# A change to a kernel

A Trainium2 kernel in Tile. Each change is traced through the code before it is run; then its result is given, and at the end why.

## The inputs

From the reference program:

~~~python
D_MODEL = 1024
BATCH = 1
SEQ = 128
DEPTH = 1
DEC_BATCH = 1
DEC_SEQ = 1024
PAST_LEN = 128
GRID_W = 64
HEAD_DIM = 64
D_A = D_MODEL
N_HEADS_A = D_A // HEAD_DIM
D_B = D_MODEL // 2
POOL_WINDOWS = (2, 4, 8, 16)
POOL_GROUPS = 4
POOL_GROUP_DIM = D_B // POOL_GROUPS
LORA_W = 64
LORA_A = 64
LORA_G = 128
D_FF = 2816
N_MOD = 9
SHIFT_W = 3 * D_A + 2 * LORA_W + 2 * LORA_A + LORA_G
MIX_IN = SHIFT_W + D_B + 2 * D_MODEL
ALPHA = (2 * DEPTH) ** 0.25
BETA = (8 * DEPTH) ** -0.25
LN_EPS = 1e-5
GN_EPS = 64e-5
kernel_name = 'hybrid_rwkv7_pool_diffusion_step'
_drawn_inputs = setup_inputs
def setup_inputs(seed: int = 0) -> dict:
    key = jax.random.key(seed)
    ks = jax.random.split(key, 32)
    f32 = jnp.float32
    nrm = lambda k, shape, scale: jax.random.normal(k, shape, f32) * scale
    return {
        'x_prompt': nrm(ks[0], (BATCH, SEQ, D_MODEL), 1.0),
        'x_sample': nrm(ks[1], (DEC_BATCH, DEC_SEQ, D_MODEL), 1.0),
        'c': nrm(ks[2], (DEC_BATCH, D_MODEL), 1.0),
        'state_rwkv': nrm(ks[3], (DEC_BATCH, DEPTH, 2, N_HEADS_A, HEAD_DIM, HEAD_DIM), 0.5),
        'c_ctx': nrm(ks[4], (D_MODEL,), 1.0),
        'w_mod': nrm(ks[5], (DEPTH, D_MODEL, N_MOD * D_MODEL), D_MODEL ** -0.5),
        'b_mod': nrm(ks[6], (DEPTH, N_MOD * D_MODEL), 0.01),
        'ln_g': 1.0 + nrm(ks[7], (DEPTH, 3, D_MODEL), 0.05),
        'ln_b': nrm(ks[8], (DEPTH, 3, D_MODEL), 0.02),
        'ffn_in': nrm(ks[9], (DEPTH, 2, D_MODEL, 2 * D_FF), D_MODEL ** -0.5),
        'ffn_out': nrm(ks[10], (DEPTH, 2, D_FF, D_MODEL), BETA * D_FF ** -0.5),
        'w_mix_in': nrm(ks[11], (DEPTH, D_MODEL, MIX_IN), D_MODEL ** -0.5),
        'mu_shift': jax.random.uniform(ks[12], (DEPTH, SHIFT_W), f32),
        'w0': nrm(ks[13], (DEPTH, 2, D_A), 0.5),
        'w_up': nrm(ks[14], (DEPTH, 2, LORA_W, D_A), LORA_W ** -0.5),
        'a0': nrm(ks[15], (DEPTH, 2, D_A), 0.5),
        'a_up': nrm(ks[16], (DEPTH, 2, LORA_A, D_A), LORA_A ** -0.5),
        'g_up': nrm(ks[17], (DEPTH, LORA_G, D_A), LORA_G ** -0.5),
        'k_k': 0.85 + nrm(ks[18], (DEPTH, D_A), 0.05),
        'k_a': 1.0 + nrm(ks[19], (DEPTH, D_A), 0.05),
        'r_k': nrm(ks[20], (DEPTH, N_HEADS_A, HEAD_DIM), 0.1),
        'lnx_g': 1.0 + nrm(ks[21], (DEPTH, D_A), 0.05),
        'lnx_b': nrm(ks[22], (DEPTH, D_A), 0.02),
        'w_o_rwkv': nrm(ks[23], (DEPTH, D_A, D_MODEL), BETA * D_A ** -0.5),
        'w_pool': nrm(ks[24], (DEPTH, POOL_GROUPS, POOL_GROUP_DIM, POOL_GROUP_DIM), POOL_GROUP_DIM ** -0.5),
        'pool_scale': 1.0 + nrm(ks[25], (DEPTH, D_B), 0.05),
        'w_o_pool': nrm(ks[26], (DEPTH, D_B, D_MODEL), BETA * D_B ** -0.5),
        'w_out': nrm(ks[27], (DEPTH, D_MODEL, D_MODEL), BETA * D_MODEL ** -0.5),
    }
def setup_inputs(seed=0):
    import zlib
    import numpy as np
    out = dict(_drawn_inputs(seed))
    spreads = {}
    factors = {'state_rwkv': 8.0, 'b_mod': 3.043, 'lnx_g': 25.742, 'lnx_b': 64.0, 'pool_scale': 8.0}
    for name, (base, spread) in spreads.items():
        noise = np.random.default_rng([zlib.crc32(name.encode()), seed]).standard_normal(out[name].shape)
        drawn = base * np.exp(spread * noise) if base else spread * noise
        out[name] = __import__('jax').numpy.asarray(drawn.astype(out[name].dtype))
    for name, factor in factors.items():
        out[name] = (out[name] * factor).astype(out[name].dtype)
    return out
~~~

## The kernel

This version passes the check below. Parts that the changes do not touch are left out, as marked.

~~~python
import math
from contextlib import ExitStack
import concourse.bass as bass
import concourse.tile as tile
from concourse import mybir
from concourse._compat import with_exitstack
F32 = mybir.dt.float32
F32R = mybir.dt.float32r
AF = mybir.ActivationFunctionType
ALU = mybir.AluOpType
AX = mybir.AxisListType
PSUM = bass.MemoryType.PSUM
DRAM = bass.MemoryType.DRAM
P = 128
TAIL = 4
MODS = 3
# ... lines 17 to 23 stand in the diff
KT = 8
# ... lines 25 to 30 stand in the diff
NFF = 22
H = 16
NP = 8
NSHIFT = 27
ALPHA = 2.0 ** 0.25
LN_EPS = 1e-5
GN_EPS = 64e-5
# ... lines 38 to 48 left out
def tile_step(ctx: ExitStack, tc: tile.TileContext, I: dict, O: dict):
    nc = tc.nc
    V, A, G, S, PE = nc.vector, nc.scalar, nc.gpsimd, nc.sync, nc.tensor
    cpool = ctx.enter_context(tc.tile_pool(name="cpool", bufs=1))
    dram = ctx.enter_context(tc.tile_pool(name="scr", bufs=1, space=DRAM))
# ... lines 54 to 57 left out
    ident, ones, bd = cst[:, 0, :], cst[:, 1, :], cst[:, 2, :]
    eps_ln = cpool.tile([P, 1], F32, name="eps_ln")
    G.memset(eps_ln, LN_EPS)
    half = cpool.tile([P, 8], F32, name="half")
    G.memset(half, -0.5)
    lna = cpool.tile([P, 2, 16], F32, name="lna")
    for i, nm in enumerate(("ln_g", "ln_b")):
# ... lines 65 to 68 left out
    V.tensor_scalar(hb0, par[:, PO["w0"]:PO["w0"] + 32], 0.5, None, ALU.mult)
    oka = cpool.tile([P, 8], F32, name="oka")
    V.tensor_scalar(oka, par[:, PO["k_a"]:PO["k_a"] + 8], -1.0, 1.0, ALU.mult, ALU.add)
    def pcol(name, i):
        return par[:, PO[name] + i:PO[name] + i + 1]
    def mcol(i, kt, seg):
        return mod[:, i * 8 + kt, seg:seg + 1]
    x1_d = [dram.tile([P, KT, BN], F32, name=f"x1_{b}") for b in range(NB)]
# ... lines 77 to 79 left out
    gab_d = [[dram.tile([P, 2, BN], F32, name=f"gab_{n}_{b}") for b in range(NB)] for n in range(8)]
    y_d = [[[dram.tile([P, 512], F32, name=f"y_{d}_{hb}_{t}") for t in range(9)] for hb in range(2)] for d in range(2)]
    yn_d = [[dram.tile([P, 4, BN], F32, name=f"yn_{hb}_{b}") for b in range(NB)] for hb in range(2)]
    qd_d = [[[dram.tile([2, 4, 6, 2, 32, 32], F32, name=f"qd_{d}_{hb}_{b}") for b in range(NB)] for hb in range(2)] for d in range(2)]
    nd_d = [[[dram.tile([32, 4, 6, 2, 32], F32, name=f"nd_{d}_{hb}_{b}") for b in range(NB)] for hb in range(2)] for d in range(2)]
    wi_d = [dram.tile([P, 16, 64], F32, name=f"wi_{u}") for u in range(18)]
    h2_d = [[dram.tile([P, KT, BN], F32, name=f"h2_{b}_{i}") for i in range(2)] for b in range(NB)]
    u_d = [dram.tile([P, T], F32, name=f"u_{g}") for g in range(4)]
    pin_d = [dram.tile([P, T], F32, name=f"pin_{g}") for g in range(4)]
# ... lines 89 to 95 stand in the diff
            look = self.look if look is None else look
            while len(self.got) < min(len(self.units), i + 1 + look):
# ... lines 98 to 106 stand in the diff
                self.got.append((h, l))
            return self.got[i]
    def mm3(ps, pairs, first=True, last=True):
        n = len(pairs)
        for k, (wh, wl, xh, xl) in enumerate(pairs):
            PE.matmul(ps, wh, xh, start=first and k == 0, stop=False)
            PE.matmul(ps, wh, xl, start=False, stop=False)
            PE.matmul(ps, wl, xh, start=False, stop=last and k == n - 1)
    def w3(w, kt):
        return w[:, kt * P:(kt + 1) * P]
    def split(t, hb, lb, kt, eng):
# ... lines 118 to 133 stand in the diff
            mp = self.psum.tile([P, 512], F32, name="lnm", tag="aux")
            PE.matmul(mp[:, :BN], ones, self.sum, start=True, stop=True)
            ms = self.t("lnms")
            A.copy(ms, mp[:, :BN])
            sq = [None, None]
            for kt in range(KT):
                if kt % 2:
                    G.tensor_tensor(acc[:, kt, :], acc[:, kt, :], ms, ALU.subtract)
                else:
                    V.tensor_tensor(acc[:, kt, :], acc[:, kt, :], mp[:, :BN], ALU.subtract)
                q = self.t("lnt")
                A.activation(q, acc[:, kt, :], AF.Square)
                if kt < 2:
                    sq[kt] = q
                else:
                    V.tensor_tensor(sq[kt % 2], sq[kt % 2], q, ALU.add)
            V.tensor_tensor(sq[0], sq[0], sq[1], ALU.add)
# ... lines 151 to 161 stand in the diff
                V.tensor_tensor(a, a, rs, ALU.mult)
                if hs is not None:
                    t = self.t("lnh")
                    for s0, s1, g in SEGS[b]:
                        A.activation(t[:, s0:s1], a[:, s0:s1], AF.Identity, bias=lnh[:, li, 1, kt, g:g + 1], scale=lnh[:, li, 0, kt, g:g + 1])
                    split(t, hs[0], hs[1], kt, V if kt % 4 == 3 else G)
                    if kt % 2:
                        V.tensor_scalar(a, a, lna[:, 0, li * 8 + kt:li * 8 + kt + 1], lna[:, 1, li * 8 + kt:li * 8 + kt + 1], ALU.mult, ALU.add)
                    else:
                        A.activation(a, a, AF.Identity, bias=lna[:, 1, li * 8 + kt:li * 8 + kt + 1], scale=lna[:, 0, li * 8 + kt:li * 8 + kt + 1])
                elif kt % 2:
                    V.tensor_scalar(a, a, pcol("ln_g", li * 8 + kt), pcol("ln_b", li * 8 + kt), ALU.mult, ALU.add)
                else:
# ... lines 175 to 186 stand in the diff
            for b in bs:
                gs[j, b] = t
        def gate(j, b, pg, pu):
            sg = tpl.tile([P, BN], F32, name="sg", tag="t", bufs=nt)
            A.activation(sg, pg[:, :BN], AF.Silu)
            lastv[0] = V.tensor_tensor(sg, sg, pu[:, :BN], ALU.mult)
            sl = slice(b * BN, (b + 1) * BN)
# ... lines 194 to 199 stand in the diff
                tick()
            gate(j, b, *pp)
        def out(js, ws, b, nm=None):
            sl = slice(b * BN, (b + 1) * BN)
            for n in range(8):
                po = psum.tile([P, 512], F32, name="po", tag="mm")
                mm3(po[:, :BN], [(w3(w[0], n), w3(w[1], n), gs[j, b][0][:, sl], gs[j, b][1][:, sl]) for j, w in zip(js, ws)])
                for s0, s1, g in SEGS[b]:
                    lastv[0] = V.scalar_tensor_tensor(accs[b][:, n, s0:s1], po[:, s0:s1], modh[:, gate_i // 4, n, g:g + 1],
                                           accs[b][:, n, s0:s1], ALU.mult, ALU.add)
                if nm is not None:
                    nm.add(n)
        M = NFF - TAIL
        if lead is None:
            ops = [("g", 0, order_b[:2]), ("g", 1, order_b[:2]), ("G", 0, order_b[2:]), ("G", 1, order_b[2:])]
        else:
            ops = [("k", 0, None), ("g", 1, order_b)]
        nxt = 2
        for j in range(0, M, 2):
            if nxt < M:
                ops.append(("g", nxt, order_b))
                nxt += 1
            else:
                ops.append(("g", M, order_b[:1]))
# ... lines 224 to 238 left out
        for kind, j, _ in ops:
# ... lines 240 to 244 left out
        def emit(i):
# ... lines 246 to 259 left out
            if kind == "g":
                gtiles(j, order_b if j < M else bs)
                kept[j] = (a, c)
                for b in bs:
                    if hook is not None:
                        hook()
                    gu(j, a, c, b)
            elif kind == "o":
                for b in bs:
                    if hook is not None:
                        hook()
                    out((j, j + 1), (a, c), b)
# ... lines 272 to 279 stand in the diff
        with tc.manual_schedule(engines={PE.engine}):
            for i in range(nmain, len(ops)):
                emit(i)
# ... lines 283 to 296 stand in the diff
        m = mod[:, i * 8:i * 8 + 8, :]
        V.tensor_tensor(m, part[:, :, :, 0], part[:, :, :, 1], ALU.add)
        V.tensor_tensor(m, m, par[:, PO["b_mod"] + i * 8:PO["b_mod"] + i * 8 + 8].unsqueeze(2).broadcast_to([P, 8, 2]), ALU.add)
        if i in (4, 7):
            li = i // 3 - 1
            V.tensor_scalar(mod1, m, 1.0, None, ALU.add)
            bc = lambda nm: par[:, PO[nm] + li * 8:PO[nm] + li * 8 + 8].unsqueeze(2).broadcast_to([P, 8, 2])
            V.tensor_tensor(lnh[:, li, 0], mod1, bc("ln_g"), ALU.mult)
            V.tensor_tensor(lnh[:, li, 1], mod1, bc("ln_b"), ALU.mult)
            V.tensor_tensor(lnh[:, li, 1], lnh[:, li, 1], mod[:, i * 8 - 8:i * 8, :], ALU.add)
        if i in (2, 8):
            V.tensor_scalar(modh[:, i // 4], m, 0.5, None, ALU.mult)
        yield
    def pool(name, bufs=1, side="left", psum=False):
        kw = dict(space=PSUM) if psum else dict(side=side)
        return tc.tile_pool(name=name, bufs=bufs, reuse_waits="tile", **kw)
# ... lines 313 to 325 stand in the diff
            return w, pad, pad[:, 195:195 + 1040].rearrange("p (r c) -> p r c", c=65)
        def proj(self, it, b, hs):
            w, pad, grid = it
            ps = self.psum.tile([P, 512], F32, name="pm", tag="mm")
            gemm(ps, w, hs, b)
            if b == 0:
                A.copy(pad[:, 1:129], ps[:, 0:128])
                A.copy(grid[:, 0:4, 0:64], ps[:, 128:384].rearrange("p (r c) -> p r c", c=64))
# ... lines 334 to 346 stand in the diff
            G.tensor_tensor(sh[:, 0:128], sh[:, 0:128], pad[:, 1:129], ALU.subtract)
            G.tensor_tensor(s3, s3, grid[:, :, 0:64], ALU.subtract)
# ... lines 349 to 448 stand in the diff
            dn = {}
            for i, nm in enumerate(("w", "a")):
                dn[nm] = [mpool.tile([P, T], F32R, name=f"{nm}d{d}") for d in range(2)]
                for d in range(2):
                    S.dma_start(dn[nm][d].bitcast(F32), dn_d[2 * i + d])
            for p in range(NP):
                rkv = []
                for i in range(3):
                    t = rkv0.pop() if rkv0 else pl.tile([P, T], F32, name="rkv", tag="rkv", bufs=4)
# ... lines 458 to 466 stand in the diff
                V.tensor_copy(lwh, lw)
                V.tensor_tensor(lwl, lw, lwh.bitcast(F32), ALU.subtract)
                kkf = pl.tile([P, T], F32, name="kkf", tag="kkf", bufs=1)
                A.activation(kkf, rkv[1], AF.Copy, scale=pcol("k_k", p))
                sq = pl.tile([P, T], F32, name="sq", tag="sq", bufs=1)
                A.activation(sq, kkf, AF.Square)
                for b in range(NB):
                    sl = slice(b * BN, (b + 1) * BN)
                    ps = paux.tile([P, 512], F32, name="pn", tag="aux")
# ... lines 476 to 478 left out
                for b in range(NB):
# ... lines 480 to 493 left out
                    ps = paux.tile([P, 512], F32, name="pv", tag="aux")
# ... lines 495 to 500 left out
                    th = {}
# ... lines 502 to 504 left out
                            ps = paux.tile([P, 512], F32, name="pl", tag="aux")
# ... lines 506 to 512 left out
                    for d in range(2):
# ... lines 514 to 526 left out
                        end = cur[:, :, 63] if d == 0 else cur[:, :, 0]
# ... lines 528 to 542 left out
                    for e in range(2):
                        es = slice(e * 64, e * 64 + 64)
                        for cc in range(6):
                            for d, (ak, al, be) in enumerate(aks):
                                PE.matmul(pq[e][d * 64:d * 64 + 64, cc, :], ak[es, cc, be:be + 64], ak[es, cc, al:al + 64], start=True, stop=True)
                    Qs = pl.tile([P, 6, 2, 64], F32, name="Qs", tag="Qs", bufs=1)
                    for e in range(2):
                        A.copy(Qs[:, :, e, :], pq[e])
                    for d in range(2):
                        for hf in range(2):
                            p0 = d * 64 + hf * 32
                            S.dma_start(qd_d[d][p // 4][b][hf, p % 4].rearrange("c e s t -> s (c e) t"),
# ... lines 555 to 565 stand in the diff
        svctx = ExitStack()
        sv = svctx.enter_context(pool("sv"))
        def chunk0(u, d):
            j = u % 9
            if d == 0 or j == 0:
                return 2 * j
# ... lines 572 to 574 left out
        def solve(i, pps):
# ... lines 576 to 578 left out
            for k in range(2):
                u = 2 * i + k
                for d in range(2):
                    c0 = chunk0(u, d)
                    cb, cc, hb = c0 // 6, c0 % 6, u // 9
# ... lines 584 to 599 left out
            W = Wb[0]
# ... lines 601 to 610 left out
            for k in range(2):
                ks = slice(16 * k, 16 * k + 16)
                pm = pps.tile([P, 16, 32], F32, name="ph", tag=TAGP[0])
# ... lines 614 to 618 left out
                pm = pps.tile([P, 16, 32], F32, name="ph", tag=TAGP[0])
                for n in range(16 * k, 16 * k + 16):
                    PE.matmul(pm[0:32, n % 16, :], Mt[32:64, n, :], W[32:64, n, 32:64], start=True, stop=True)
                    PE.matmul(pm[96:128, n % 16, :], Mt[64:96, n, :], W[64:96, n, 0:32], start=True, stop=True)
                A.mul(W[0:32, ks, 32:64], pm[0:32], -1.0)
                A.mul(W[96:128, ks, 0:32], pm[96:128], -1.0)
                S.dma_start(wi_d[2 * i + k], W[:, ks])
        TAGP = ["aux"]
        with pool("m2") as pl:
            solve(0, paux)
# ... lines 629 to 635 stand in the diff
            for g, w in enumerate(WINDOWS):
                hw = w // 2
                base = (hw, TC + 3 * hw)
                invc = pl.tile([P, T], F32, name="invc", tag="invc", bufs=1)
                S.dma_start(invc, I["invc"][g].unsqueeze(0).broadcast_to([P, T]))
                pp = pl.tile([P, T + 32], F32, name="pp", tag="pp", bufs=2)
                G.memset(pp[:, 0:hw], 0.0)
                G.memset(pp[:, hw + TC:TC + 3 * hw], 0.0)
                G.memset(pp[:, T + 3 * hw:T + 4 * hw], 0.0)
                S.dma_start(pp[:, hw:hw + TC], pin_d[g][:, 0:TC])
                S.dma_start(pp[:, TC + 3 * hw:T + 3 * hw], pin_d[g][:, TC:])
                n, st, src = T + 4 * hw, 1, pp
                while st < w:
                    n -= st
                    dst = pl.tile([P, T + 32], F32, name="ws", tag="ws", bufs=3)
                    G.tensor_tensor(dst[:, :n], src[:, :n], src[:, st:st + n], ALU.add)
                    src = dst
                    st *= 2
                for o, ln, bs in ((0, TC, base[0]), (TC, T - TC, base[1])):
                    m = src[:, bs - hw:bs - hw + ln]
# ... lines 656 to 661 stand in the diff
    sgctx = ExitStack()
    gwpool = sgctx.enter_context(pool("gw", side="right"))
    sg = sgctx.enter_context(pool("sg", side="right"))
    gunits = []
    for b in range(NB):
        gunits += [(mix[31 + n], D) for n in range(EARLY, 8)]
        gunits.append((I["w_pool"].rearrange("p g c -> p (g c)"), 512))
        for n in range(8):
            gunits += [(mix[39 + n], D), (I["w_op"][n // 2][:, n % 2 * 512:n % 2 * 512 + 512], 512)]
    BO = (1, 0, 2)
    GW = Weights(gwpool, gunits, look=1, raw=2, hl=2, eng="p")
    def steps3(ps, trip, first=True, last=True):
        n = len(trip)
        for k, (wh, wl, xh, xl) in enumerate(trip):
# ... lines 676 to 681 left out
    def filler(psG):
        u = 0
        for b in range(NB):
# ... lines 685 to 688 left out
            def proj():
                ps = psG.tile([P, 512], F32, name="pm", tag="mm")
                w = GW.get(u)
                yield from steps3(ps[:, :BN], [(w3(w[0], i), w3(w[1], i), hh[0][:, i, :], hh[1][:, i, :]) for i in range(KT)])
                gt = sg.tile([P, BN], F32, name="gt", tag="gt", bufs=3)
                A.activation(gt, ps[:, :BN], AF.Sigmoid)
                return gt
# ... lines 696 to 721 left out
    with pool("s1") as pl, pool("spa", 2, psum=True) as psA, pool("spx", 2, psum=True) as psX, \
# ... lines 723 to 750 left out
        def slot(d, s):
            return s % 2 if d == 0 else 1 - s % 2
        def load(u):
            hb, q, cs = steps[2 * u]
            c = ctxs[u] = {"ak": {}, "LM": {}, "KBT": {}}
            for d in range(2):
                c0 = cs[d] // 2 * 2
                vh = slice(64, 128) if d == 0 else slice(0, 64)
                r0 = (c0 % 6) * 64
                S.dma_start(vus[d][u % 2][vh].rearrange("p k h v -> p k (h v)"),
                            vt_d[c0 // 6][r0:r0 + 128, 512 * hb:512 * hb + 512].rearrange("(k t) c -> t k c", k=2))
            c["W"] = pl.tile([P, 4, 2, 2, 64], F32, name="W", tag="W", bufs=2)
            S.dma_start(c["W"].rearrange("p a k e t -> p (a k e) t"), wi_d[u])
# ... lines 764 to 796 left out
        def main(s):
# ... lines 798 to 801 left out
            W = [c["W"][:, :, m[d]] for d in range(2)]
# ... lines 803 to 831 left out
            for d in range(2):
                Sc, Sb = states[q, d]
                sp = psM.tile([P, 4, 64], F32, name="sp", tag="m")
# ... lines 835 to 862 left out
        def group_norm(hb, tt):
# ... lines 864 to 882 left out
            vr = gn.tile([P, 8], F32, name="gvr", tag="gvr", bufs=2)
# ... lines 884 to 912 left out
        for _ in range(AHEAD):
# ... lines 914 to 934 left out
        for _ in fl:
# ... lines 936 to 938 left out
    with pool("e1", 9) as bpool, pool("et") as et, pool("ep", 6, psum=True) as psum, pool("ea", 2, psum=True) as paux:
        def blk(nm, dt=F32R):
            return bpool.tile([P, KT, BN], dt, name=nm, tag="blk")
        ys, ms, accs, hs = {}, {}, {}, {}
        gu = [0]
        pwctx = ExitStack()
        wpool = pwctx.enter_context(pool("pw", side="right"))
        pun = []
        W = Weights(wpool, pun, look=2, raw=2, hl=4, eng="pv")
        ectx = ExitStack()
        pl = ectx.enter_context(pool("e2"))
# ... lines 950 to 968 left out
                    ps = psum.tile([P, 512], F32, name="pm", tag="mm")
# ... lines 970 to 972 left out
        def w_o(b, at=None, mid=None):
            ms[b] = mh, ml = blk("mh"), blk("ml")
            for n in range(8):
# ... lines 976 to 979 left out
                ps = psum.tile([P, 512], F32, name="pm", tag="mm")
                gemm(ps, nextw(), ys, b)
                t = pl.tile([P, BN], F32, name="mt", tag="uf", bufs=2)
                V.tensor_tensor(t, gt[:, 0, :], ps[:, :BN], ALU.mult)
                G.tensor_tensor(t, t, gt[:, 1, :], ALU.add)
                split(t, mh, ml, n, G)
                tick()
        def w_out(b):
# ... lines 988 to 994 stand in the diff
                for s0, s1, g in SEGS[b]:
# ... lines 996 to 1003 stand in the diff
            pun += g_up + wo[:5] + g_up + wo[5:] + wo[:3] + g_up + wo[3:] + wt + wo + wt + wt
            yg(BO[0])
            w_o(BO[0], 5, BO[1])
            w_o(BO[1], 3, BO[2])
            w_out(BO[0])
            w_o(BO[2])
            w_out(BO[1])
            w_out(BO[2])
# ... lines 1012 to 1018 stand in the diff
        gctx.close()
def _constants(np):
    f = np.float32
    cst = np.zeros((P, 3, P), f)
    cst[:, 0] = np.eye(P, dtype=f)
    cst[:, 1] = 1.0 / D
# ... lines 1025 to 1047 left out
            inv[g, o:o + n] = (1.0 / cnt).astype(f)
    return {"cst": cst, "rmask": rm.reshape(P, 2, BN), "smask": sm, "invc": inv, "id32": idm}
def _layout(np, inputs):
    q = {k: np.asarray(v) for k, v in inputs.items()}
    c = np.ascontiguousarray
    a = {}
    x = np.concatenate([q["x_prompt"][0], q["x_sample"][0]], 0)
# ... lines 1055 to 1061 stand in the diff
    tiled = lambda w: c(w.reshape(w.shape[0] // P, P, w.shape[1] // P, P).transpose(2, 1, 0, 3).reshape(w.shape[1] // P, P, w.shape[0]))
    a["w_mix"] = tiled(q["w_mix_in"][0])
    a["w_o"] = tiled(q["w_o_rwkv"][0])
    a["w_out"] = tiled(q["w_out"][0])
    a["w_op"] = c(tiled(q["w_o_pool"][0]).reshape(4, 2, P, 512).transpose(0, 2, 1, 3).reshape(4, P, D))
    a["w_pool"] = c(q["w_pool"][0].transpose(1, 0, 2))
    up = np.stack([q["w_up"][0].reshape(P, D), q["a_up"][0].reshape(P, D)])
    up = up.reshape(2, 2, 64, NP, P).transpose(3, 2, 0, 1, 4).reshape(NP, 64, 4, P)
# ... lines 1070 to 1096 left out
~~~

## The check

Each version is built for the chip and then run in the instruction-level simulator with its race detector on. The run must end, and the outputs must be finite and agree with the reference within bounds. A version can fail by a data race, a semaphore race, a deadlock, NaN or inf, wrong values, a read of memory that it has not written, or a refusal by the build. The simulator fills memory that was never written with NaN and refuses most reads of bytes that still belong to an earlier tile. Tile gives a tile its slot at its first write; tiles of one tag take their slots in the order in which the code first writes them, while other ready work may be reordered; a deadlock over slots is found when the kernel is built.

## Change 1, to the kernel above

~~~diff
--- before.py
+++ after.py
@@ -17,7 +17,8 @@
 EARLY = 8
 AHEAD = 60
 SPREAD = (7, 7, 12)
-GAP = 3
+GAP = 2
+GAPR = 2
 TENG = "pv"
 EW = 128 + 1040
 D = 1024
@@ -25,6 +26,7 @@
 T = 1152
 TC = 128
 BN = 384
+PADW = 1300
 NB = 3
 CH = 64
 NCHUNK = T // CH
@@ -89,7 +91,8 @@
     dn_d = [dram.tile([P, T], F32, name=f"dn_{i}") for i in range(4)]
     gd_d = dram.tile([P, T], F32, name="gd_d")
     class Weights:
-        def __init__(self, pool, units, look=1, raw=2, hl=3, eng="pv"):
+        def __init__(self, pool, units, look=1, raw=2, hl=3, eng="pv", more=None):
+            self.more = more
             self.pool, self.units, self.look, self.raw, self.hl, self.eng = pool, units, look, raw, hl, eng
             self.got = []
         def get(self, i, look=None):
@@ -98,9 +101,10 @@
                 j = len(self.got)
                 src, w = self.units[j]
                 r = self.pool.tile([P, D], F32, name="wr", tag="wr", bufs=self.raw)
+                pl = self.more if self.more is not None and j % 4 > 1 else self.pool
                 S.dma_start(r[:, :w], src)
-                h = self.pool.tile([P, D], F32R, name="wh", tag="wh", bufs=self.hl)
-                l = self.pool.tile([P, D], F32R, name="wl", tag="wl", bufs=self.hl)
+                h = pl.tile([P, D], F32R, name="wh", tag="wh", bufs=self.hl)
+                l = pl.tile([P, D], F32R, name="wl", tag="wl", bufs=self.hl)
                 A.copy(h[:, :w], r[:, :w])
                 e = G if self.eng[j % len(self.eng)] == "p" else V
                 e.tensor_tensor(l[:, :w], r[:, :w], h[:, :w].bitcast(F32), ALU.subtract)
@@ -118,16 +122,24 @@
         A.copy(hb[:, kt, :], t)
         eng.tensor_tensor(lb[:, kt, :], t, hb[:, kt, :].bitcast(F32), ALU.subtract)
     class Norm:
-        def __init__(self, b, acc, li, pl, psum, nt, hs=None, dst=None):
-            self.b, self.acc, self.li, self.pl, self.psum, self.nt, self.hs, self.dst = b, acc, li, pl, psum, nt, hs, dst
+        def __init__(self, b, acc, li, pl, psum, nt, hs=None, dst=None, per=1):
+            self.b, self.acc, self.li, self.pl, self.psum, self.nt, self.hs, self.dst, self.per = b, acc, li, pl, psum, nt, hs, dst, per
         def t(self, nm):
             return self.pl.tile([P, BN], F32, name=nm, tag="t", bufs=self.nt)
         def add(self, n):
+            acc = self.acc
             if n == 1:
                 self.sum = self.t("lns")
-                G.tensor_tensor(self.sum, self.acc[:, 0, :], self.acc[:, 1, :], ALU.add)
-            elif n > 1:
-                G.tensor_tensor(self.sum, self.sum, self.acc[:, n, :], ALU.add)
+                G.tensor_tensor(self.sum, acc[:, 0, :], acc[:, 1, :], ALU.add)
+            elif n == 3:
+                self.odd = self.t("lns")
+                V.tensor_tensor(self.odd, acc[:, 2, :], acc[:, 3, :], ALU.add)
+            elif n in (4, 6):
+                G.tensor_tensor(self.sum, self.sum, acc[:, n, :], ALU.add)
+            elif n in (5, 7):
+                V.tensor_tensor(self.odd, self.odd, acc[:, n, :], ALU.add)
+            if n == 7:
+                V.tensor_tensor(self.sum, self.sum, self.odd, ALU.add)
         def run(self):
             b, acc, li = self.b, self.acc, self.li
             yield
@@ -151,11 +163,20 @@
             for _ in range(GAP):
                 yield
             vp = self.psum.tile([P, 512], F32, name="lnv", tag="aux")
-            PE.matmul(vp[:, :BN], ones, sq[0], start=True, stop=True)
-            sd = self.t("lnd")
-            A.activation(sd, vp[:, :BN], AF.Sqrt, bias=eps_ln)
+            for i in range(3):
+                PE.matmul(vp[:, i:i + 1], sq[0][:, i * P:(i + 1) * P], ones[:, 0:1], start=True, stop=True, skip_group_check=True)
+            vr = cpool.tile([P, 3], F32, name="lnvr", tag="lnvr", bufs=2)
+            V.tensor_scalar(vr, vp[:, 0:3], LN_EPS, None, ALU.add)
+            G.tensor_tensor(vr, vr, half[:, 0:3], ALU.pow)
+            dg = self.t("lnd")
+            V.scalar_tensor_tensor(dg.rearrange("p (i t) -> p i t", i=3), ident.unsqueeze(1).broadcast_to([P, 3, P]), float(D),
+                                   vr.unsqueeze(2).broadcast_to([P, 3, P]), ALU.mult, ALU.mult)
+            for _ in range(GAPR):
+                yield
+            rp = self.psum.tile([P, 512], F32, name="lnr", tag="aux")
+            PE.matmul(rp[:, :BN], ones, dg, start=True, stop=True)
             rs = self.t("lnr")
-            V.reciprocal(rs, sd)
+            A.copy(rs, rp[:, :BN])
             hs, dst = self.hs, self.dst
             for kt in range(KT):
                 a = acc[:, kt, :]
@@ -175,12 +196,20 @@
                     A.activation(a, a, AF.Identity, bias=pcol("ln_b", li * 8 + kt), scale=pcol("ln_g", li * 8 + kt))
                 if dst is not None:
                     S.dma_start(dst[:, kt, :], a)
+                if (kt + 1) % self.per == 0:
+                    yield
     pending, lastv = [], [None]
     def tick():
-        for g in list(pending):
-            if next(g, "end") == "end":
-                pending.remove(g)
-    def ffn(which, hs, accs, W, pl, tpl, psum, gate_i, norm, nt, hook=None, order_b=(0, 1, 2), lead=None):
+        for e in list(pending):
+            if next(e[1], "end") == "end":
+                pending.remove(e)
+    def need(b):
+        while any(e[0] == b for e in pending):
+            tick()
+    def start(nm):
+        pending.append((nm.b, nm.run()))
+        next(pending[-1][1])
+    def ffn(which, hs, accs, W, pl, tpl, psum, gate_i, norm, nt, hook=None, order_b=(0, 1, 2), lead=None, h1=None):
         gs = {}
         def gtiles(j, bs):
             t = [pl.tile([P, EW], F32R, name=nm, tag=nm, bufs=3) for nm in ("gh", "gl")]
@@ -194,6 +223,8 @@
             A.copy(gs[j, b][0][:, sl], sg)
             G.tensor_tensor(gs[j, b][1][:, sl], sg, gs[j, b][0][:, sl].bitcast(F32), ALU.subtract)
         def gu(j, a, c, b):
+            if hs is not h1:
+                need(b)
             pp = [psum.tile([P, 512], F32, name="pg", tag="mm") for _ in range(2)]
             for w, ps in zip((a, c), pp):
                 gemm(ps, w, hs, b)
@@ -272,8 +303,7 @@
             else:
                 nm = norm(bs[0])
                 out((j, j + 1), (a, c), bs[0], nm)
-                pending.append(nm.run())
-                next(pending[-1])
+                start(nm)
         for i in range(nmain):
             emit(i)
         W.eng = TENG
@@ -283,14 +313,13 @@
             yield
     mod1 = cpool.tile([P, 8, 2], F32, name="mod1")
     modh = cpool.tile([P, 3, 8, 2], F32, name="modh")
-    def modulation(pl, silc, i):
-        part = pl.tile([P, 8, 2, 2], F32, name="mpart", tag="mpart", bufs=2)
+    def modulation(silc, wms, i):
+        part = cpool.tile([P, 8, 2, 2], F32, name="mpart", tag="mpart", bufs=2)
         for kt in range(8):
             for hf in range(2):
-                w = pl.tile([P, 512], F32, name="wm", tag="wm", bufs=2)
+                w, jk = wms[hf], wms[2]
                 S.dma_start(w, I["w_mod"][i * 8 + kt][:, hf * 512:hf * 512 + 512])
                 for s in range(2):
-                    jk = pl.tile([P, 512], F32, name="jk", tag="jk", bufs=1)
                     V.scalar_tensor_tensor(jk, w, 1.0, silc[:, s, hf * 512:hf * 512 + 512], ALU.mult, ALU.mult, accum_out=part[:, kt, s, hf:hf + 1])
                 if kt < 7 or hf == 0:
                     yield
@@ -313,13 +342,8 @@
     def gemm(ps, w, hs, b, nk=KT, off=0):
         mm3(ps[:, :BN], [(w3(w[0], off + k), w3(w[1], off + k), hs[b][0][:, k, :], hs[b][1][:, k, :]) for k in range(nk)])
     class Shift:
-        def __init__(self, pl, n, spl, psum):
-            self.spl, self.psum, self.n = spl, psum, 0
-            self.pads = []
-            for i in range(n):
-                t = pl.tile([P, 1300], F32, name=f"pad{i}")
-                G.memset(t, 0.0)
-                self.pads.append(t)
+        def __init__(self, pads, spl, psum):
+            self.pads, self.spl, self.psum, self.n = pads, spl, psum, 0
         def begin(self, w):
             pad = self.pads[self.n % len(self.pads)]
             self.n += 1
@@ -334,13 +358,16 @@
             else:
                 r0 = 4 + (b - 1) * 6
                 A.copy(grid[:, r0:r0 + 6, 0:64], ps[:, :BN].rearrange("p (r c) -> p r c", c=64))
-        def end(self, it, c, out, tag, bufs):
+        def load(self, it, tag, bufs):
             w, pad, grid = it
             sh = self.spl.tile([P, EW], F32R, name="sh", tag=tag, bufs=bufs).bitcast(F32)
             S.dma_start(sh[0::2, 0:128], pad[0::2, 0:128])
             S.dma_start(sh[1::2, 0:128], pad[1::2, 2:130])
             for j, o in enumerate((-1, 1, -65, 65)):
                 S.dma_start(sh[j::4, 128:], pad[j::4, 195 + o:195 + o + 1040])
+            return sh
+        def end(self, it, c, out, sh):
+            w, pad, grid = it
             mu = pcol("mu", c)
             s3 = sh[:, 128:].rearrange("p (r c) -> p r c", c=65)[:, :, 0:64]
             o3 = out[:, TC:].rearrange("p (r c) -> p r c", c=64)
@@ -349,100 +376,135 @@
             V.scalar_tensor_tensor(out[:, 0:TC], sh[:, 0:128], mu, pad[:, 1:129], ALU.mult, ALU.add)
             V.scalar_tensor_tensor(o3, s3, mu, grid[:, :, 0:64], ALU.mult, ALU.add)
     PCst = cpool.tile([P, 2, NCHUNK, NP], F32, name="PCst")
-    hctx = ExitStack()
+    hctx, slctx = ExitStack(), ExitStack()
     hpool = hctx.enter_context(pool("hpool", 6, "right"))
     def hblocks(nm):
         return [(hpool.tile([P, KT, BN], F32R, name=f"{nm}h{b}", tag="hb"), hpool.tile([P, KT, BN], F32R, name=f"{nm}l{b}", tag="hb"))
                 for b in range(NB)]
-    with pool("facc") as facc, pool("f1w", side="right") as wpool, pool("f1p", 6, psum=True) as psum, pool("f1a", 2, psum=True) as paux:
+    wpool = slctx.enter_context(pool("mw", side="right"))
+    slab = slctx.enter_context(pool("slab", side="right"))
+    with pool("facc") as facc, pool("f1w", side="right") as wmore, pool("f1p", 6, psum=True) as psum, pool("f1a", 2, psum=True) as paux:
         accs = [facc.tile([P, KT, BN], F32, name=f"acc{b}") for b in range(NB)]
         hs = hblocks("h1")
-        W = Weights(wpool, [(I["ffn_in"][0, 0, i], D) for i in range(2)], look=2, raw=2, hl=4, eng="pvv")
+        W = Weights(wpool, [(I["ffn_in"][0, 0, i], D) for i in range(2)], look=2, raw=2, hl=2, eng="vpv", more=wmore)
+        fm = slab.tile([P, 3 * PADW], F32, name="fm", tag="slab")
+        silc = fm[:, 0:2 * D].rearrange("p (s d) -> p s d", s=2)
+        wms = [fm[:, 2 * D + i * 512:2 * D + i * 512 + 512] for i in range(3)]
         with pool("st") as sp:
             cc = sp.tile([P, KT, 2], F32, name="cc")
             S.dma_start(cc, I["ccT"])
             A.activation(cc, cc, AF.Silu)
             m01 = sp.tile([P, 8, 2, 2], F32, name="m01")
             lead = [[psum.tile([P, 512], F32, name="pg", tag="mm") for _ in range(2)] for b in range(NB)]
-            for kt in range(KT):
-                w = sp.tile([P, 2, KT, P], F32, name="w01", tag="w01", bufs=3)
-                S.dma_start(w, I["w_mod01"][kt])
+            def mods01(kt):
+                w1 = sp.tile([P, KT, P], F32, name="w1", tag="w1", bufs=6)
+                S.dma_start(w1, I["w_mod1"][kt])
+                if kt == 0:
+                    W.get(0, 0)
+                    S.dma_start(silc, I["cc"].unsqueeze(0).broadcast_to([P, 2, D]))
+                    A.activation(silc, silc, AF.Silu)
+                w0 = sp.tile([P, D], F32, name="w0", tag="w1", bufs=6)
+                S.dma_start(w0, I["w_mod"][kt])
                 for b in range(NB):
                     S.dma_start(accs[b][:, kt, :], I["xT"][b][:, kt, :])
-                pm = paux.tile([P, 2, 2], F32, name="pmod", tag="aux")
-                for i in range(2):
-                    for k in range(KT):
-                        PE.matmul(pm[:, i, :], w[:, i, k, :], cc[:, k, :], start=(k == 0), stop=(k == KT - 1), skip_group_check=True)
-                for i in range(2):
-                    V.tensor_scalar(m01[:, kt, i, :], pm[:, i, :], pcol("b_mod", i * 8 + kt), float(i), ALU.add, ALU.add)
+                W.get(1, 0)
+                pm = paux.tile([P, 2], F32, name="pmod", tag="aux")
+                for k in range(KT):
+                    PE.matmul(pm, w1[:, k, :], cc[:, k, :], start=(k == 0), stop=(k == KT - 1), skip_group_check=True)
+                for s in range(2):
+                    jk = sp.tile([P, D], F32, name="jk", tag="jk", bufs=1)
+                    V.scalar_tensor_tensor(jk, w0, 1.0, silc[:, s, :], ALU.mult, ALU.mult, accum_out=m01[:, kt, 0, s:s + 1])
+                V.tensor_scalar(m01[:, kt, 1, :], pm, pcol("b_mod", 8 + kt), 1.0, ALU.add, ALU.add)
+                V.tensor_scalar(m01[:, kt, 0, :], m01[:, kt, 0, :], pcol("b_mod", kt), None, ALU.add)
                 for b in range(NB):
                     t = sp.tile([P, BN], F32, name="hf", tag="hf", bufs=4)
                     for s0, s1, g in SEGS[b]:
-                        V.tensor_scalar(t[:, s0:s1], accs[b][:, kt, s0:s1], m01[:, kt, 1, g:g + 1], m01[:, kt, 0, g:g + 1], ALU.mult, ALU.add)
-                    split(t, hs[b][0], hs[b][1], kt, V if b == 2 else G)
-                    V.tensor_scalar(accs[b][:, kt, :], accs[b][:, kt, :], ALPHA, None, ALU.mult)
-                    for w_, ps in zip((W.get(0, 0), W.get(1, 0)), lead[b]):
-                        mm3(ps[:, :BN], [(w3(w_[0], kt), w3(w_[1], kt), hs[b][0][:, kt, :], hs[b][1][:, kt, :])], kt == 0, kt == KT - 1)
+                        if b == 2:
+                            A.activation(t[:, s0:s1], accs[b][:, kt, s0:s1], AF.Identity, bias=m01[:, kt, 0, g:g + 1], scale=m01[:, kt, 1, g:g + 1])
+                        else:
+                            V.tensor_scalar(t[:, s0:s1], accs[b][:, kt, s0:s1], m01[:, kt, 1, g:g + 1], m01[:, kt, 0, g:g + 1], ALU.mult, ALU.add)
+                    split(t, hs[b][0], hs[b][1], kt, G)
+                    A.mul(accs[b][:, kt, :], accs[b][:, kt, :], ALPHA)
+            with tc.manual_schedule(engines={PE.engine, S.engine}):
+                for kt in range(KT + 1):
+                    if kt < KT:
+                        mods01(kt)
+                    if kt:
+                        k = kt - 1
+                        for b in range(NB):
+                            for w_, ps in zip((W.got[0], W.got[1]), lead[b]):
+                                mm3(ps[:, :BN], [(w3(w_[0], k), w3(w_[1], k), hs[b][0][:, k, :], hs[b][1][:, k, :])], k == 0, k == KT - 1)
         with pool("f1") as fp:
-            fctx = ExitStack()
-            fm = fctx.enter_context(pool("fm"))
-            silc = fm.tile([P, 2, D], F32, name="silc")
-            S.dma_start(silc, I["cc"].unsqueeze(0).broadcast_to([P, 2, D]))
-            A.activation(silc, silc, AF.Silu)
             hs2 = hblocks("h2")
             def mods():
                 for i in range(2, 9):
-                    yield from modulation(fm, silc, i)
-                fctx.close()
+                    yield from modulation(silc, wms, i)
             mg = mods()
             def hook():
                 with tc.issue_after(lastv[0].ins):
                     for _ in range(MODS):
                         next(mg, None)
             mix = I["w_mix"]
-            for _ in ffn(0, hs, accs, W, fp, fp, psum, 2, lambda b: Norm(b, accs[b], 0, fp, paux, 6, hs2[b], x1_d[b]), 6, hook, lead=lead):
+            for _ in ffn(0, hs, accs, W, fp, fp, psum, 2, lambda b: Norm(b, accs[b], 0, fp, paux, 6, hs2[b], x1_d[b], 4 if b == 2 else 1), 6, hook, lead=lead, h1=hs):
                 hs = hs2
-                with pool("pads") as pp:
-                    shift = Shift(pp, 3, fp, psum)
-                    d0 = len(W.units)
-                    W.units += [(mix[24 + i], D) for i in range(3)]
-                    its = [shift.begin(W.get(d0 + i)) for i in range(3)]
-                    for b in range(3):
-                        for it in its:
-                            shift.proj(it, b, hs)
-                            tick()
-                    for u, nm in enumerate(("w", "a", "g")):
-                        t = fp.tile([P, EW], F32R, name=f"d{nm}", tag="gh", bufs=3).bitcast(F32)
-                        t = t[:, 0:T]
-                        shift.end(its[u], 24 + u, t, "gl", 3)
-                        if nm == "w":
-                            A.activation(t, t, AF.Tanh)
-                        if nm == "g":
-                            A.activation(t, t, AF.Sigmoid)
-                            S.dma_start(gd_d, t)
-                        else:
-                            th = fp.tile([P, EW], F32R, name="th", tag="gh", bufs=3)[:, 0:T]
-                            tl = fp.tile([P, EW], F32R, name="tl", tag="gl", bufs=3)[:, 0:T]
-                            A.copy(th, t)
-                            G.tensor_tensor(tl, t, th.bitcast(F32), ALU.subtract)
-                            for d in range(2):
-                                r, q = slice(d * 64, d * 64 + 64), slice(64 - d * 64, 128 - d * 64)
-                                S.dma_start(dn_d[2 * u + d][r], th[r].bitcast(F32))
-                                S.dma_start(dn_d[2 * u + d][q], tl[r].bitcast(F32))
-            for b in range(NB):
-                for i in range(2):
-                    S.dma_start(h2_d[b][i], hs[b][i].bitcast(F32))
-    with pool("mw", side="right") as wpool, pool("mp", 4, psum=True) as psum, pool("ma", 2, psum=True) as paux, \
+                slot = slab.tile([P, 3 * PADW], F32, name="pads", tag="slab")
+                pads = [slot[:, i * PADW:(i + 1) * PADW] for i in range(3)]
+                for t in pads:
+                    G.memset(t, 0.0)
+                shift = Shift(pads, fp, psum)
+                d0 = len(W.units)
+                W.units += [(mix[24 + i], D) for i in (0, 1, 2, 3)]
+                its = {i: shift.begin(W.get(d0 + i)) for i in (2, 0, 1)}
+                def pin0(b):
+                    ps = psum.tile([P, 512], F32, name="pm", tag="mm")
+                    gemm(ps, W.get(d0 + 3), hs, b)
+                    tick()
+                    t = fp.tile([P, BN], F32, name="pin", tag="t", bufs=6)
+                    A.copy(t, ps[:, :BN])
+                    S.dma_start(pin_d[0][:, b * BN:(b + 1) * BN], t)
+                dsh = {}
+                for b in range(2):
+                    for i in range(3):
+                        shift.proj(its[i], b, hs)
+                        tick()
+                pin0(0)
+                pin0(1)
+                need(2)
+                for i in (2, 3, 0, 1):
+                    if i == 3:
+                        pin0(2)
+                    else:
+                        shift.proj(its[i], 2, hs)
+                        dsh[i] = shift.load(its[i], "gl", 3)
+                for u, nm in ((2, "g"), (0, "w"), (1, "a")):
+                    t = fp.tile([P, EW], F32R, name=f"d{nm}", tag="gh", bufs=3).bitcast(F32)
+                    t = t[:, 0:T]
+                    shift.end(its[u], 24 + u, t, dsh[u])
+                    if nm == "w":
+                        A.activation(t, t, AF.Tanh)
+                    if nm == "g":
+                        A.activation(t, t, AF.Sigmoid)
+                        S.dma_start(gd_d, t)
+                    else:
+                        th = fp.tile([P, EW], F32R, name="th", tag="gh", bufs=3)[:, 0:T]
+                        tl = fp.tile([P, EW], F32R, name="tl", tag="gl", bufs=3)[:, 0:T]
+                        A.copy(th, t)
+                        G.tensor_tensor(tl, t, th.bitcast(F32), ALU.subtract)
+                        for d in range(2):
+                            r, q = slice(d * 64, d * 64 + 64), slice(64 - d * 64, 128 - d * 64)
+                            S.dma_start(dn_d[2 * u + d][r], th[r].bitcast(F32))
+                            S.dma_start(dn_d[2 * u + d][q], tl[r].bitcast(F32))
+    with pool("mp", 4, psum=True) as psum, pool("ma", 2, psum=True) as paux, \
             pool("mq", 2, psum=True) as psQ:
         units = []
         for p in range(NP):
             units += [(mix[p], D), (mix[8 + p], D), (mix[16 + p], D)]
-        units += [(mix[j], D) for j in (27, 28, 29, 30)] + [(mix[31 + n], D) for n in range(EARLY)]
+        units += [(mix[j], D) for j in (28, 29, 30)] + [(mix[31 + n], D) for n in range(EARLY)]
         W = Weights(wpool, units, look=1, raw=2, hl=2)
         with pool("m1") as pl:
-            shift = Shift(pl, 2, pl, psum)
+            shift = Shift(pads[:2], pl, psum)
             rkv0 = [pl.tile([P, T], F32, name="rkv", tag="rkv", bufs=4)]
-            rmask = pl.tile([P, 2, BN], F32, name="rmask")
+            rmask = pads[2][:, 0:2 * BN].rearrange("p (d t) -> p d t", d=2)
             S.dma_start(rmask, I["rmask"])
             mctx = ExitStack()
             mpool = mctx.enter_context(pool("m0"))
@@ -458,9 +520,11 @@
                     it = shift.begin(W.get(3 * p + i))
                     for b in range(NB):
                         shift.proj(it, b, hs)
-                    shift.end(it, 8 * i + p, t, "sh", 2)
+                    shift.end(it, 8 * i + p, t, shift.load(it, "sh", 2))
                     rkv.append(t)
-                lw = pl.tile([P, 4, P], F32, name="lw", tag="lw", bufs=1)
+                if 1 <= p < 7:
+                    S.dma_start(h2_d[(p - 1) // 2][(p - 1) % 2], hs[(p - 1) // 2][(p - 1) % 2].bitcast(F32))
+                lw = pads[2][:, 2 * BN:2 * BN + 512].rearrange("p (i c) -> p i c", i=4)
                 S.dma_start(lw, I["wa_up"][p])
                 lwh = pl.tile([P, 4, P], F32R, name="lwh", tag="lwh", bufs=1)
                 lwl = pl.tile([P, 4, P], F32R, name="lwl", tag="lwl", bufs=1)
@@ -555,11 +619,11 @@
                                         Qs[p0:p0 + 32, :, :, 32 * hf:32 * hf + 32].rearrange("s c e t -> s (c e) t"))
                     S.dma_start(nd_d[0][p // 4][b][:, p % 4].rearrange("s c e t -> s (c e) t"), Qs[0:32, :, :, 32:64].rearrange("s c e t -> s (c e) t"))
                     S.dma_start(nd_d[1][p // 4][b][:, p % 4].rearrange("s c e t -> s (c e) t"), Qs[96:128, :, :, 0:32].rearrange("s c e t -> s (c e) t"))
-            for g in range(4):
+            for g in range(1, 4):
                 pin = pl.tile([P, EW], F32R, name="pin", tag="sh", bufs=2).bitcast(F32)
                 for b in range(NB):
                     ps = psum.tile([P, 512], F32, name="pm", tag="mm")
-                    gemm(ps, W.get(24 + g), hs, b)
+                    gemm(ps, W.get(23 + g), hs, b)
                     A.copy(pin[:, b * BN:(b + 1) * BN], ps[:, :BN])
                 S.dma_start(pin_d[g], pin[:, 0:T])
             mctx.close()
@@ -629,7 +693,7 @@
             for n in range(EARLY):
                 for b in range(NB):
                     ps = psum.tile([P, 512], F32, name="pm", tag="mm")
-                    gemm(ps, W.get(28 + n), hs, b)
+                    gemm(ps, W.get(27 + n), hs, b)
                     ga = pl.tile([P, BN], F32, name="ga", tag="ga", bufs=3)
                     A.activation(ga, ps[:, :BN], AF.Sigmoid)
                     S.dma_start(gab_d[n][b][:, 0, :], ga)
@@ -656,6 +720,7 @@
                     V.tensor_tensor(m, m, invc[:, o:o + ln], ALU.mult)
                     G.tensor_tensor(m, m, pp[:, bs:bs + ln], ALU.subtract)
                     S.dma_start(u_d[g][:, o:o + ln], m)
+    slctx.close()
     hctx.close()
     gctx = ExitStack()
     gn = gctx.enter_context(pool("gn", side="right"))
@@ -988,7 +1053,7 @@
             acc = accs[b] = blk("ac", F32)
             S.dma_start(acc, x1_d[b])
             hs[b] = (blk("h3h"), blk("h3l"))
-            nm = Norm(b, acc, 1, et, paux, 6, hs[b])
+            nm = Norm(b, acc, 1, et, paux, 6, hs[b], per=2)
             for n in range(8):
                 ps = psum.tile([P, 512], F32, name="pm", tag="mm")
                 gemm(ps, nextw(), ms, b)
@@ -996,8 +1061,7 @@
                     V.scalar_tensor_tensor(acc[:, n, s0:s1], ps[:, s0:s1], mcol(5, n, g), acc[:, n, s0:s1], ALU.mult, ALU.add)
                 nm.add(n)
                 tick()
-            pending.append(nm.run())
-            next(pending[-1])
+            start(nm)
         with tc.manual_schedule(engines={PE.engine}):
             g_up = [(I["g_up"], D)]
             wo, wt = [[(I[a][n], D) for n in range(8)] for a in ("w_o", "w_out")]
@@ -1012,7 +1076,7 @@
         ectx.close()
         W.eng = "pvv"
         with pool("f2") as fp:
-            for _ in ffn(1, hs, accs, W, fp, et, psum, 8, lambda b: Norm(b, accs[b], 2, et, paux, 6, None, O["yT"][b]), 6, order_b=BO):
+            for _ in ffn(1, hs, accs, W, fp, et, psum, 8, lambda b: Norm(b, accs[b], 2, et, paux, 6, None, O["yT"][b], 8 if b == 2 else 1), 6, order_b=BO):
                 while pending:
                     tick()
         pwctx.close()
@@ -1055,7 +1119,7 @@
     a["xT"] = c(x.reshape(NB, BN, KT, P).transpose(0, 3, 2, 1))
     a["cc"] = c(np.stack([q["c_ctx"], q["c"][0]]))
     a["ccT"] = c(a["cc"].reshape(2, KT, P).transpose(2, 1, 0))
-    a["w_mod01"] = c(q["w_mod"][0][:, :2 * D].reshape(KT, P, 2, KT, P).transpose(3, 1, 2, 0, 4))
+    a["w_mod1"] = c(q["w_mod"][0][:, D:2 * D].reshape(KT, P, KT, P).transpose(2, 1, 0, 3))
     a["w_mod"] = c(q["w_mod"][0].reshape(D, 72, P).transpose(1, 2, 0))
     a["ffn_in"] = c(q["ffn_in"][0].reshape(2, KT, P, 2, NFF, P).transpose(0, 4, 3, 2, 1, 5).reshape(2, NFF, 2, P, D))
     a["ffn_out"] = c(q["ffn_out"][0].reshape(2, NFF, P, D))
~~~

### Trace

1. The diff in order.
- Constants: `GAP` 3 to 2, new `GAPR = 2`, `PADW = 1300`.
- `Weights`: optional second pool `more` for `wh`/`wl` when `j % 4 > 1`.
- `Norm.add`: two partial sums, `sum` on GpSimd and `odd` on VectorE, both of tag "t".
- `Norm.run`: the variance is taken per token, `vr` in tag "lnvr", `dg` a diagonal, `rp` in tag "aux". A yield is added every `per` columns.
- `tick`, `need`, `start`: `pending` holds pairs `(b, generator)`. `gu` calls `need(b)` unless `hs is h1`.
- `modulation`: its work buffers `w` and `jk` are slices of `fm`, and `part` is in `cpool`.
- `Shift`: pads come from outside, and `end` is split into `load` and `end`.
- First FFN: weights pool `mw`, `slab`, and a new lead computation for modulations 0 and 1.
- After the FFN: pads in the slab, new projection order, `pin0`, and explicit `need(2)`.
- Mixing phase: `rmask` and `lw` in `pads[2]`, h2 stores spread over p, unit indices 23+g and 27+n.
- `w_out` uses `per=2`, and the last norm uses 8 for b 2. The layout has `w_mod1`.

2. New variance arithmetic. `PE.matmul(vp[:, i:i + 1], sq[0][:, i * P:(i + 1) * P], ones[:, 0:1], ...)` has K=128, M=128, N=1, and `ones` holds 1/D, so token i*128+m lands on partition m, column i. Does the second `start=True` destroy column 0? The Trainium skill's PSUM page says the start flag clears bits over the bank, not data, and nothing accumulates here. `vr` is (var+eps) to the power -0.5. `dg` is D·vr on the diagonal, and `ones.T @ dg` gives vr[t] on every partition. The scale is right. VectorE reads PSUM, GpSimd only SBUF: legal.

3. Partial sums. n=1: columns 0 and 1 into `sum`; n=3: 2 and 3 into `odd`; 4 and 6 into `sum`; 5 and 7 into `odd`; n=7 joins them. All eight columns appear once.

4. Slots of tag "t", six. At a yield a norm holds one tile: `sq[0]` over GAP, `dg` over GAPR, `rs` over the column yields. The mean segment peaks at `ms`, `sq[0]`, `sq[1]`, `q`, four. Two other norms with one each make six, and `q` frees itself. In `w_out`, `sum` and `odd` stand beside one norm's `dg` or `rs` and a transient. No cycle appears.

5. Weights and units. `j % 4 > 1` sends units 2, 3, 6, 7 to `f1w`; each pool has two slots per tag, four in all as before with `hl=4`. In the mixing phase the list lost unit 27, so 28, 29, 30 stand at indices 24 to 26; `23 + g` for g=1..3 gives 24..26, and early gates start at 27. Closed.

6. Lead. `w0` loads `I["w_mod"][kt]`, [128, 1024], the shift rows; `silc` is loaded and passed through Silu at kt 0 before its first read. `w_mod1` has [P, KT, P] per kt. The products give `m01[:, kt, 0, s]`, with b_mod added; index 1 gets b_mod and 1.0. PE takes column kt-1 one trip later, after `split` of kt-1 was issued: kt 0 in trip 1, kt 7 in trip 8. Six `mm` banks and two `aux` make eight.

7. Slab. `fm` has 3900 columns: `silc` 0..2047, the three work slices 2048..3583. `pads` takes the same slot, so its first memset waits for `fm`. Later `rmask` takes 768 of the third pad and `lw` 512 more, 1280 of 1300. These are slices of one tile, so earlier `load` reads order the overwrite.

8. Now the norm's schedule against its readers. `start(nm)` runs to the first yield. Tick 1 emits the mean and stops at GAP yield one; tick 2 is the second. Tick 3 emits `vp` to `dg` and stops at GAPR yield one; tick 4 the second. Tick 5 emits `rp`, `rs` and column 0. With `per=1` tick 5+k emits column k, so column 7 of hs2 is written by tick 12. In the earlier version GAP 3 put all eight columns in tick 4.

9. Which ticks come before the reads? `gu` skips `need` in the first FFN, because `h1=hs` is the same object. The body has `for b in range(2)`, three `shift.proj(its[i], b, hs)` each followed by a tick, and no `need(0)` or `need(1)`; only `need(2)` is there. Each `gu` gives two ticks, one per weight.

10. Norm 0 first. After `start` for b 0, block 1 can give up to four `gu` (TAIL = 4), eight ticks, and block 2 as many: sixteen, above twelve. It closes if the tail runs block by block; the lines that list the tail ops are left out.

11. Norm 1. By its start, block 1's four units are done, since `out` reads their `gs`. With `order_b` 0, 1, 2, only block 2's remain: at most four `gu`, eight ticks. `out` and `nm.add` have no tick. Then `start` for b 2, and the body: three projections of b 0 give ticks 9, 10, 11. Tick 11 emits column 6. The next call is `shift.proj(its[0], 1, hs)`, whose `gemm` reads `hs[1][0][:, k, :]` for k=0..7 with no tick inside. Column 7 of h2h1 and h2l1 is written only by the tick after that.

12. Does something else order it? A tracker sees a read before its write in code, so the later write would wait for the read, not the reverse. `manual_schedule` of PE keeps code order. `hpool` has six slots of tag "hb", and h1 fills all six, so column 7 of the new tile's bytes last belonged to an h1 tile. Could a hidden tick in `emit` make up the difference? The lines before the `if kind == "g"` branch are left out; one tick there would close the count, but no printed line gives it.

13. Norm 2: `need(2)` drains it before the projections of b 2, so `hs[2]` is whole. In the second FFN `h1` is None and `need(b)` covers every block. In `w_out` the later reads of `hs` are those same `gu`. Only block 1 in the first phase stands open.

14. Weighing. The diagonal, slots, units and slab hold. The count in step 11 falls one tick short on the most generous printed reading: the projection of block 1 reads column 7 of an h2 tile that has not been written there. It does not depend on timing, only on code order. The forecast is a read of unwritten bytes or an earlier tile's bytes; the doubt left is the hidden part of the tail and of `emit`.

Verdict before the run: it reads memory that it has not written, or goes out of bounds (chance of passing: 30 in 100).

### Result

The version read memory that it had not written, or went out of bounds.

~~~text
RuntimeError: Attempt to read data for sbuf tensor h2h1_740 (id: 94) accessed memory that's potentially conflicting with
  - h1l1_252 (line 382, id: 24)
~~~

## Trying a fix

Step 11 found it: `h2h1_740` (id 94) is the high h2 tile of block 1, read by its first body projection; `h1l1_252` (line 382, id 24) last owned the bytes. `need(b)` before each block's projections supplies the missing writes, whatever `GAP`, `GAPR` or the tail count.

~~~diff
--- before.py
+++ after.py
@@ -465,4 +465,5 @@
                 dsh = {}
                 for b in range(2):
+                    need(b)
                     for i in range(3):
                         shift.proj(its[i], b, hs)
~~~

`need(0)` and `need(1)` drain those norms before the first projection of their block, so every column of `hs[b]` is written earlier in code; `pin0(0)` and `pin0(1)` come later still. `need(1)` also advances norm 2 by a tick or two, which changes its interleaving but not its order of allocations or the six "t" slots. The remaining doubt is a fault in the slab or mixing phase that this read hid. Chance of passing: 84 in 100.

The patched version passed the check.

The pass confirms that the drain closes the read of block 1; the patched version was not run on a chip. The patch cures the fault and keeps every part of the change, giving up only some freedom to emit norm 2 later. The forecast's "by a tick or two" guesses at left-out tail lines: the drain takes two if block 2's tail gave eight ticks, more if it gave fewer. Its doubt about the slab brought no failure.

## Why change 1 failed

In program order a read of a tile has to come after the writes of the bytes that it reads; where the read comes first, no dependency that Tile derives can make it wait for them. The change set this off with the new yield after each column, one more gap tick in all (`GAP` plus `GAPR` is 4, where `GAP` was 3), and no drain for block 1. With the column yields and the old three gap ticks alone, column 7 would fall in tick 11, so at the most generous count of step 11 the extra gap tick decides. Before it, one tick, the fourth, wrote all eight columns, and a like loop over the blocks was safe without a drain.

On a chip the matmul would take stale h1 low parts as h2 and give wrong projections, so the harm is real.

The trace in hindsight. Step 11 decided it, with steps 8 and 9 supplying the tick schedule and the absent `need(1)`. The recount agrees: column k in tick 5+k, column 7 in tick 12, and at most 8 + 3 = 11 ticks before block 1's first projection.

Steps 10 to 12 rested on left-out lines of the tail and of `emit`. The failure settles their main doubt: no hidden tick made up the shortfall. It also bears out step 12 on whose bytes the missing column held. Block 0's tiles are not the ones reported, which fits step 10. The patched version passed with the drain alone, so no second fault stood behind this read in the check.

To carry over. When a generator that writes a tile is cut into more yields, count its ticks to the last column against the ticks issued before each reader, added gap ticks included. Where the count falls short, or cannot be made sure, look for an explicit drain before that block's first read, whichever block it is.
